# A change to a kernel

A Trainium2 kernel in Tile for eight cores. Each change is traced through the code before it is run; then its result is given, and at the end why.

## The inputs

From the reference program:

~~~python
D_MODEL = 1024
BATCH = 1
SEQ = 1024
DEPTH = 1
CHUNK = 64
Q_BLOCK = 128
HEAD_DIM = 64
H_FOX = 8
H_CHK = 8
W_FOX = H_FOX * HEAD_DIM
W_CHK = H_CHK * HEAD_DIM
LEFT_CHUNKS = 8
MAX_REL = 128
N_REL = 2 * MAX_REL + 1
N_BRANCH = 2
D_FF = 4 * D_MODEL
EPS = 1e-6
NEG = -1e30
N_IN = 3 * W_FOX + H_FOX + 3 * W_CHK + N_BRANCH * D_MODEL
SPLITS = tuple(np.cumsum([W_FOX, W_FOX, W_FOX, H_FOX, W_CHK, W_CHK, W_CHK]).tolist())
kernel_name = "hybrid_fox_chunkattn_gated_block"
_drawn_inputs = setup_float32
def setup_float32(seed: int = 0) -> dict:
    key = jax.random.key(0)
    ks = jax.random.split(key, 14)
    nrm = lambda k, shape, fan_in: jax.random.normal(k, shape, jnp.float32) * (fan_in ** -0.5)
    x = jax.random.normal(ks[0], (BATCH, SEQ, D_MODEL), jnp.float32)
    norm1 = 1.0 + 0.02 * jax.random.normal(ks[1], (DEPTH, D_MODEL), jnp.float32)
    w_in = nrm(ks[2], (DEPTH, D_MODEL, N_IN), D_MODEL)
    forget_bias = jnp.linspace(1.0, 6.0, H_FOX, dtype=jnp.float32)[None, :] + 0.1 * jax.random.normal(ks[3], (DEPTH, H_FOX), jnp.float32)
    rel_bias = 0.5 * jax.random.normal(ks[4], (DEPTH, H_CHK, N_REL), jnp.float32)
    w_branch_a = nrm(ks[5], (DEPTH, W_FOX, D_MODEL), W_FOX)
    w_branch_b = nrm(ks[6], (DEPTH, W_CHK, D_MODEL), W_CHK)
    w_out = nrm(ks[7], (DEPTH, D_MODEL, D_MODEL), D_MODEL)
    norm2 = 1.0 + 0.02 * jax.random.normal(ks[8], (DEPTH, D_MODEL), jnp.float32)
    w_up = nrm(ks[9], (DEPTH, D_MODEL, D_FF), D_MODEL)
    w_down = nrm(ks[10], (DEPTH, D_FF, D_MODEL), D_FF)
    final_norm = 1.0 + 0.02 * jax.random.normal(ks[11], (D_MODEL,), jnp.float32)
    return {"x": x, "norm1": norm1, "w_in": w_in, "forget_bias": forget_bias,
            "rel_bias": rel_bias, "w_branch_a": w_branch_a, "w_branch_b": w_branch_b,
            "w_out": w_out, "norm2": norm2, "w_up": w_up, "w_down": w_down,
            "final_norm": final_norm}
def setup_float32(seed=0):
    import zlib
    import numpy as np
    out = dict(_drawn_inputs(seed))
    spreads = {}
    factors = {'norm1': 8.0, 'norm2': 9.905, 'final_norm': 7.974}
    for name, (base, spread) in spreads.items():
        noise = np.random.default_rng([zlib.crc32(name.encode()), seed]).standard_normal(out[name].shape)
        drawn = base * np.exp(spread * noise) if base else spread * noise
        out[name] = __import__('jax').numpy.asarray(drawn.astype(out[name].dtype))
    for name, factor in factors.items():
        out[name] = (out[name] * factor).astype(out[name].dtype)
    return out
def setup_inputs():
    return {k: jnp.asarray(v).astype(jnp.bfloat16) for k, v in setup_float32(0).items()}
~~~

## The kernel

This version passes the check below.

~~~python
import concourse.bass as bass
from concourse import mybir
from concourse.libnrt import PhysicalAddress, get_dma_mask_from_physical, logical_to_physical_core_id
BF = mybir.dt.bfloat16
F32 = mybir.dt.float32
HF = mybir.dt.float16
ACT = mybir.ActivationFunctionType
ALU = mybir.AluOpType
AX = mybir.AxisListType
NEG = -1e30
GROUPS = [list(range(8))]
EPS = 1e-6
def input_shard_spec():
    eight = ("core_a", "core_b", "hbm")
    return {
        "x": (None, eight, None),
        "forget_bias": (None, eight),
        "rel_bias": (None, eight, None),
    }
def kernel(tc, ins, outs):
    with tc.manual_schedule():
        body(tc, ins, outs)
def body(tc, ins, outs):
    nc = tc.nc
    P = 128
    x = ins["x"][0]
    w_in = ins["w_in"][0]
    out = outs[0][0]
    def after(a, b):
        tc.add_manual_dep(a.ins, b.ins.name, mybir.DependencyInfo(mybir.DependencyClass.Sync, mybir.DependencyReason.DATA),
                          reason="load pacing")
    with (
        tc.sbuf_pool(name="const", bufs=1) as cp,
        tc.sbuf_pool(name="wts", bufs=1) as wp,
        tc.sbuf_pool(name="act", bufs=1) as ap_,
        tc.sbuf_pool(name="wk", bufs=2) as wk,
        tc.psum_pool(name="ps", bufs=1) as pp,
        tc.tile_pool(name="dram", bufs=1, space=bass.MemoryType.DRAM) as dp,
    ):
        nbufs = {"A": 3, "B": 2}
        def bank(tag, dt=F32):
            return pp.tile([P, 512 if dt == F32 else 1024], dt, name="b" + tag, tag=tag, bufs=nbufs.get(tag, 1))
        xo = ap_.tile([P, 1024], BF, name="xo")
        nc.sync.dma_start(out=xo[:], in_=x)
        rb = cp.tile([1, 384], BF, name="rb")
        nc.scalar.dma_start(out=rb[:, 0:257], in_=ins["rel_bias"][0])
        nr1 = cp.tile([P, P], BF, name="nr1", tag="nr1")
        nr2 = cp.tile([8, P], BF, name="nr2")
        nc.scalar.dma_start(out=nr1[0:8, :], in_=ins["norm1"][0].rearrange("(k p) -> k p", p=P))
        nc.scalar.preload_act_table_set("natural_log_exp_and_others")
        epsb = cp.tile([P, 1], F32, name="epsb")
        nc.vector.memset(epsb[:], EPS)
        pid = nc.sync.partition_id()
        wq = wp.tile([P, 8, 256], BF, name="wq", tag="wq")
        wv = wp.tile([P, 8, 129], BF, name="wv")
        w_in_r = w_in.rearrange("(k p) n -> p k n", p=P)
        def wq_load(t, g, off):
            return nc.sync.dma_start(out=t[:, :, 64 * g:64 * g + 64], in_=w_in_r[:, :, bass.ds(pid * 64 + off, 64)])
        for g, off in enumerate((0, 1544, 512, 2056)):
            wq_load(wq, g, off)
        ident = cp.tile([P, P], BF, name="ident")
        nc.gpsimd.memset(ident[:], 0.0)
        nc.gpsimd.affine_select(out=ident[:], in_=ident[:], compare_op=ALU.not_equal, fill=1.0,
                                base=0, pattern=[[-1, P]], channel_multiplier=1)
        identh = cp.tile([P, P], HF, name="identh", tag="idh")
        nc.gpsimd.tensor_copy(out=identh[:], in_=ident[:])
        xT = [wp.tile([P, 2, 8, 256], HF, name=f"xT{h}", tag=f"g2{h}") for h in range(2)]
        scope = tc.collective(replica_groups=GROUPS, shared_outs=[t[:] for t in xT], sems=4)
        cc = scope.__enter__()
        a0 = cp.tile([P, P], BF, name="a0")
        a1 = cp.tile([P, P], BF, name="a1")
        def hankel(v):
            return bass.AP(tensor=v.tensor, offset=v.offset, ap=[[1, P], [1, P]])
        rbd = dp.tile([1, 384], BF, name="rbd")
        nc.gpsimd.dma_start(out=a0[:], in_=hankel(ins["rel_bias"][0, 0:1, 1:2]))
        fb = cp.tile([P, 1], BF, name="fb")
        nc.gpsimd.dma_start(out=fb[:], in_=ins["forget_bias"][0:1, 0:1].to_broadcast([P, 1]))
        b256 = cp.tile([P, 1], BF, name="b256")
        def pe_warm(n, tag="E"):
            pw = bank(tag)
            for _ in range(n):
                nc.tensor.matmul(pw[:, 0:128], lhsT=ident[:], rhs=ident[:], start=True, stop=True)
        pe_warm(24)
        gT = cp.tile([P, 16], F32, name="gT")
        def norm_t(i, t):
            pg = bank("D", BF)
            nc.tensor.transpose(pg[:, 0:8], t, ident[0:8, 0:8])
            nc.vector.tensor_copy(out=gT[:, 8 * i:8 * i + 8], in_=pg[:, 0:8])
        def xk(k, b0, nb):
            return xT[k // 4][:, k // 2 % 2, b0:b0 + nb, k % 2 * P:k % 2 * P + P]
        junk = wk.tile([P, 1024], BF, name="junk", bufs=1)
        ss = wk.tile([P, 2], F32, name="ss", bufs=1)
        rstd = wk.tile([P, 1], F32, name="rstd", bufs=1)
        xn = wk.tile([P, 1024], HF, name="xn", tag="pT", bufs=3)
        xm = ap_.tile([P, 4, 256], HF, name="xm")
        nc.scalar.activation(out=junk[:, 0:512], in_=xo[:, 0:512], func=ACT.Square, accum_out=ss[:, 0:1])
        nc.vector.tensor_tensor_reduce(out=junk[:, 512:1024], in0=xo[:, 512:1024], in1=xo[:, 512:1024], scale=1.0 / 1024, scalar=EPS,
                                       op0=ALU.mult, op1=ALU.add, accum_out=ss[:, 1:2])
        nc.vector.tensor_copy(out=rb[:, 257:384], in_=rb[:, 256:257].to_broadcast([1, 127]))
        norm_t(0, nr1[0:8, :])
        pe_warm(6)
        nc.scalar.activation(out=rstd[:], in_=ss[:, 0:1], func=ACT.Ln, scale=1.0 / 1024, bias=ss[:, 1:2])
        nc.scalar.activation(out=rstd[:], in_=rstd[:], func=ACT.Exp, scale=-0.5)
        nc.scalar.dma_start(out=rbd[:], in_=rb[:])
        for c in (slice(0, 256), slice(256, 1024)):
            nc.vector.tensor_scalar(out=xn[:, c], in0=xo[:, c], scalar1=rstd[:], scalar2=None, op0=ALU.mult)
        incs = []
        for c in range(4):
            if c % 2 == 0:
                pt = bank("A", HF)
            else:
                pe_warm(4)
            for kk in range(2):
                k = 2 * c + kk
                nc.tensor.transpose(pt[:, k % 4 * P:k % 4 * P + P], xn[:, k * P:k * P + P], identh[:])
            src = pt[:, c % 2 * 256:c % 2 * 256 + 256].rearrange("p (k t) -> p k t", k=2)
            dst = xm[:, c, :].rearrange("p (k t) -> p k t", k=2)
            if c % 2 == 0:
                nc.vector.tensor_tensor(out=dst, in0=src, in1=gT[:, 2 * c:2 * c + 2].unsqueeze(2).to_broadcast([P, 2, P]), op=ALU.mult)
            else:
                for kk in range(2):
                    xlast = nc.scalar.activation(out=dst[:, kk], in_=src[:, kk], func=ACT.Copy, scale=gT[:, 2 * c + kk:2 * c + kk + 1])
            incs.append(cc.remote_dma_broadcast_einops(xT[c // 2][:, c % 2], xm[:, c, :], remote_sem=cc.sems[c], repeat="R p f -> S p R f"))
        for c in range(4):
            cc.wait_inc(cc.sems[c], incs[c], acquire=[xT[c // 2][:, c % 2]])
        scope.__exit__(None, None, None)
        nc.gpsimd.dma_start(out=b256[96:97, :], in_=ins["rel_bias"][0, 0:1, 256:257])
        nc.scalar.dma_start(out=a1[:], in_=hankel(rbd[0:1, 129:130]))
        nc.scalar.dma_start(out=nr2[:], in_=ins["norm2"][0].rearrange("(k p) -> k p", p=P))
        after(wq_load(wv, 0, 1024), xlast)
        wq_load(wv, 1, 2568)
        with nc.allow_non_contiguous_dma(reason="forget column"):
            nc.sync.dma_start(out=wv[:, :, 128:129], in_=w_in_r[:, :, bass.ds(pid + 1536, 1)])
        wg = wp.tile([P, 8, 256], BF, name="wg", tag="wg")
        for g in range(2):
            nc.sync.dma_start(out=wg[:, :, 128 * g:128 * g + 128], in_=w_in_r[:, :, bass.ds(pid * 128 + 3080 + 1024 * g, 128)])
        QA = ap_.tile([P, 1024], HF, name="QA", tag="QA")
        KA = ap_.tile([P, 1024], HF, name="KA", tag="KA")
        QC = ap_.tile([P, 1024], HF, name="QC", tag="QC")
        KC = ap_.tile([P, 1024], HF, name="KC", tag="KC")
        V = ap_.tile([P, 8, 2, 65], BF, name="V")
        for t in (KC, QC):
            nc.gpsimd.memset(t[64:128, :], 0.0)
        nc.gpsimd.memset(KC[64:65, :], -64.0)
        halves = [t[96:98, :].rearrange("p (b h t) -> p b h t", b=8, h=2) for t in (KC, QC)]
        nc.gpsimd.memset(halves[0][:, :, 0, :], -65504.0)
        nc.gpsimd.memset(halves[1][:, :, 1, :], 65504.0)
        nc.gpsimd.memset(KC[96:97, :], 1.0)
        nc.gpsimd.tensor_copy(out=QC[96:97, :], in_=b256[96:97, :].to_broadcast([1, 1024]))
        nc.gpsimd.memset(a0[0:64, 0:64], NEG)
        anti = cp.tile([P, P], BF, name="anti")
        nc.gpsimd.memset(anti[:], 0.0)
        nc.gpsimd.affine_select(out=anti[:], in_=anti[:], compare_op=ALU.not_equal, fill=1.0,
                                base=-127, pattern=[[1, P]], channel_multiplier=1)
        nc.gpsimd.memset(V[:, :, :, 64:65], 1.0)
        for t in (QA, KA):
            nc.gpsimd.memset(t[64:128, :], 0.0)
        nc.gpsimd.memset(KA[64:65, :], -64.0)
        nc.gpsimd.memset(QA[96:98, :], -64.0)
        mcau = cp.tile([P, P], BF, name="mcau")
        nc.gpsimd.memset(mcau[:], 0.0)
        nc.gpsimd.affine_select(out=mcau[:], in_=mcau[:], compare_op=ALU.is_ge, fill=NEG,
                                base=0, pattern=[[-1, P]], channel_multiplier=1)
        tri = cp.tile([P, P], F32, name="tri")
        nc.gpsimd.memset(tri[:], 1.0)
        nc.gpsimd.affine_select(out=tri[:], in_=tri[:], compare_op=ALU.is_ge, fill=0.0,
                                base=0, pattern=[[1, P]], channel_multiplier=-1)
        onesf = cp.tile([P, P], F32, name="onesf")
        nc.gpsimd.memset(onesf[:], 1.0)
        identf = cp.tile([P, P], F32, name="identf")
        nc.gpsimd.tensor_copy(out=identf[:], in_=ident[:])
        ident2 = cp.tile([P, P], BF, name="ident2")
        nc.gpsimd.tensor_scalar(out=ident2[:], in0=ident[:], scalar1=2.0, scalar2=None, op0=ALU.mult)
        spair = cp.tile([P, P], F32, name="spair")
        for h in range(2):
            nc.gpsimd.tensor_tensor(out=spair[:, 64 * h:64 * h + 64], in0=identf[:, 0:64], in1=identf[:, 64:128], op=ALU.add)
        squad = cp.tile([P, P], F32, name="squad")
        for h in range(4):
            nc.gpsimd.tensor_tensor(out=squad[:, 32 * h:32 * h + 32], in0=spair[:, 0:32], in1=spair[:, 32:64], op=ALU.add)
        spairb = cp.tile([P, P], BF, name="spairb", tag="idh")
        squadb = cp.tile([P, P], BF, name="squadb", tag="nr1")
        nc.gpsimd.tensor_copy(out=spairb[:], in_=spair[:])
        nc.gpsimd.tensor_copy(out=squadb[:], in_=squad[:])
        fcol = wk.tile([P, 8], F32, name="fcol", bufs=1)
        vg = {}
        def vgroup(b0, tag):
            nb = min(3, 8 - b0)
            vg[b0] = pv = bank(tag)
            for j in range(nb):
                for k in range(8):
                    nc.tensor.matmul(pv[:, j * 129:j * 129 + 129], lhsT=xk(k, b0 + j, 1).squeeze(1),
                                     rhs=wv[:, k, :], start=(k == 0), stop=(k == 7))
        def vevict(b0):
            nb = min(3, 8 - b0)
            v3 = vg[b0][:, 0:nb * 129].rearrange("p (b c) -> p b c", c=129)
            nc.scalar.copy(out=V[:, b0:b0 + nb, :, 0:64], in_=v3[:, :, 0:128].rearrange("p b (h c) -> p b h c", h=2))
            nc.vector.tensor_scalar(out=fcol[:, b0:b0 + nb], in0=v3[:, :, 128], scalar1=fb[:], scalar2=None, op0=ALU.add)
        def qk_evict(typ, th):
            pq, pk = pqk[th]
            Q, K = (QA, KA) if typ == 0 else (QC, KC)
            s = slice(512 * th, 512 * th + 512)
            r = slice(64 * typ, 64 * typ + 64)
            nc.vector.tensor_copy(out=K[0:64, s], in_=pk[r, :])
            nc.scalar.activation(out=Q[0:64, s], in_=pq[r, :], func=ACT.Copy, scale=0.125)
        pe_warm(14)
        pqk = [(bank("A"), bank("A")), (bank("B"), bank("B"))]
        for c in range(4):
            for th in range(2):
                for k in (2 * c, 2 * c + 1):
                    for t, o in zip(pqk[th], (0, 128)):
                        nc.tensor.matmul(t[:], lhsT=wq[:, k, o:o + 128], rhs=xk(k, 4 * th, 4), start=(k == 0), stop=(k == 7))
        bnat = cp.tile([P, 256], BF, name="bnat")
        pbn = bank("D")
        for n, t in enumerate((a0, a1)):
            nc.tensor.matmul(pbn[:, P * n:P * n + P], lhsT=t[:], rhs=anti[:], start=True, stop=True)
        qk_evict(1, 0)
        nc.vector.tensor_copy(out=bnat[:], in_=pbn[:, 0:256])
        lab = wk.tile([P, 8], F32, name="lab", bufs=1)
        lf = wk.tile([P, 8], F32, name="lf", bufs=1)
        lx = wk.tile([P, 8], F32, name="lx", bufs=1)
        def forget1():
            nc.vector.scalar_tensor_tensor(out=lf[:], in0=fcol[:], scalar=0.0, in1=lab[:], op0=ALU.min, op1=ALU.subtract)
            nc.vector.tensor_tensor_scan(out=lx[:], data0=onesf[:, 0:8], data1=lf[:], initial=0.0, op0=ALU.mult, op1=ALU.add)
            nc.vector.tensor_tensor(out=lx[:], in0=lx[:], in1=lf[:], op=ALU.subtract)
        def forget2():
            pl = bank("D")
            nc.tensor.matmul(pl[0:8, 0:128], lhsT=lf[:], rhs=tri[:], start=True, stop=False)
            nc.tensor.matmul(pl[0:8, 0:128], lhsT=lx[:], rhs=onesf[:], start=False, stop=True)
            cs = wk.tile([8, P], F32, name="cs", bufs=1)
            cpc = wk.tile([8, 2, P], HF, name="cpc", bufs=1)
            nc.vector.tensor_scalar(out=cs[:], in0=pl[0:8, 0:128], scalar1=1.0 / 64, scalar2=None, op0=ALU.mult)
            nc.gpsimd.tensor_copy(out=cpc[:, 0, :], in_=cs[:])
            nc.gpsimd.tensor_tensor(out=cpc[:, 1, :], in0=cs[:], in1=cpc[:, 0, :], op=ALU.subtract)
            for i in range(2):
                nc.gpsimd.dma_start(out=KA[96 + i:97 + i, :].rearrange("o (b t) -> o b t", b=8), in_=cpc[:, i, :])
        wab = [wp.tile([P, 8, 512], BF, name=f"wab{h}", tag=f"g4{h}") for h in range(2)]
        wu = wp.tile([P, 8, 4096], BF, name="wu")
        wu_r = ins["w_up"][0].rearrange("(k p) n -> p k n", p=P)
        wd_r = ins["w_down"][0].rearrange("(k p) n -> p k n", p=P)
        wd = [None] * 8
        loads = []
        def load(o, i, dep=None):
            d = nc.sync.dma_start(out=o, in_=i)
            if len(loads) >= 3:
                after(d, loads[-3])
            if dep is not None:
                after(d, dep)
            loads.append(d)
        for b, n in enumerate(("w_branch_b", "w_branch_a")):
            for g in range(2):
                load(wab[1 - b][64 * g:64 * g + 64], ins[n][0].rearrange("(r p) n -> p r n", p=64)[:, :, 512 * g:512 * g + 512])
        def load_wu(c, dep=None):
            for h in range(2):
                load(wu[:, 4 * h:4 * h + 4, 512 * c:512 * c + 512], wu_r[:, 4 * h:4 * h + 4, 512 * c:512 * c + 512], dep)
        wo = wp.tile([P, 8, 1024], BF, name="wo", tag="g3")
        wo_r = ins["w_out"][0].rearrange("(k p) n -> p k n", p=P)
        gsrc = [ap_.tile([P, 8, P], BF, name=f"gsrc{g}", tag=f"gsrc{g}") for g in range(2)]
        gq = []
        def gate_unit(g, th):
            box = {}
            def mm(k):
                if k == 0:
                    box["p"] = bank("E")
                nc.tensor.matmul(box["p"][:], lhsT=wg[:, k, 128 * g:128 * g + 128], rhs=xk(k, 4 * th, 4),
                                 start=(k == 0), stop=(k == 7))
            def ev():
                nc.scalar.activation(out=gsrc[g][:, 4 * th:4 * th + 4, :],
                                     in_=box["p"][:].rearrange("p (s t) -> p s t", s=4), func=ACT.Tanh, scale=0.5)
            gq.extend([(lambda k=k: mm(k), ev if k == 7 else None) for k in range(8)])
        for g in (1, 0):
            for th in range(2):
                gate_unit(g, th)
        oT = [ap_.tile([P, 8, P], BF, name=f"oT{t}", tag=f"oT{t}") for t in range(2)]
        on = [ap_.tile([P, 8, 64], BF, name=f"on{t}") for t in range(2)]
        oall = [ap_.tile([P, 8, P], BF, name=f"oall{t}") for t in range(2)]
        gall = [ap_.tile([P, 8, P], BF, name=f"gall{g}") for g in range(2)]
        steps = [[(1, 0), (1, 1)], [(1, 2)], [(1, 3)], [(1, 4)], [(1, 5)], [(1, 6)], [(1, 7)],
                 [(0, 7)], [(0, 6)], [(0, 5)], [(0, 4)], [(0, 2), (0, 3)], [(0, 0), (0, 1)]]
        S = len(steps)
        state = {}
        def pack(s):
            banks = []
            for n, (typ, i) in enumerate(steps[s]):
                js = list(range(i + 1)) if typ == 0 else list(range(i, max(0, i - 4) - 1, -1))
                if not banks or len(banks[-1]) + len(js) > 4:
                    banks.append([])
                for j in js:
                    if len(banks[-1]) == 4:
                        banks.append([])
                    banks[-1].append((n, typ, i, j))
            return banks
        def score(d, typ, i, j, transposed):
            Q, K = (QA, KA) if typ == 0 else (QC, KC)
            qs, ks = slice(i * P, i * P + P), slice(j * P, j * P + P)
            extra = None
            kr = 98
            if typ == 0:
                if j == i:
                    extra = (mcau, ident)
            elif j >= i - 1:
                kr = 96
                extra = (anti, a0 if j == i else a1)
            elif j > i - 4:
                kr = 97
            l, r = (K[0:kr, ks], Q[0:kr, qs]) if transposed else (Q[0:kr, qs], K[0:kr, ks])
            extra = extra if transposed else None
            nc.tensor.matmul(d, lhsT=l, rhs=r, start=True, stop=extra is None)
            if extra is not None:
                nc.tensor.matmul(d, lhsT=extra[0][:], rhs=extra[1][:], start=False, stop=True)
        def nat(s):
            mx = wk.tile([P, 4], BF, name="mx", bufs=3)
            segs = []
            for pc in pack(s):
                sn = bank("A")
                for b, (n, typ, i, j) in enumerate(pc):
                    score(sn[:, b * P:b * P + P], typ, i, j, False)
                for n in sorted({e[0] for e in pc}):
                    mine = [(b, e) for b, e in enumerate(pc) if e[0] == n]
                    typ, i = mine[0][1][1:3]
                    if typ == 1:
                        add = [b for b, e in mine if e[3] >= i - 1]
                    else:
                        add = [b for b, e in mine if e[3] == i]
                    rest = [b for b, e in mine if b not in add]
                    for cs, m in ((rest, None), (add, mcau if typ == 0 else bnat)):
                        if cs:
                            segs.append((n, sn[:, cs[0] * P:(cs[-1] + 1) * P], m))
            for n in range(len(steps[s])):
                mine = [e for e in segs if e[0] == n]
                mp = wk.tile([P, 4], BF, name="mp", bufs=4) if len(mine) > 1 else None
                for e, (_, src, m) in enumerate(mine):
                    dst = mx[:, n:n + 1] if mp is None else mp[:, e:e + 1]
                    if m is None:
                        nc.vector.tensor_reduce(out=dst, in_=src, axis=AX.X, op=ALU.max)
                    else:
                        w = src.shape[-1]
                        nc.vector.tensor_tensor_reduce(out=junk[:, 0:w], in0=src, in1=m[:, 0:w], scale=1.0, scalar=-3.0e38,
                                                       op0=ALU.add, op1=ALU.max, accum_out=dst)
                if mp is not None:
                    nc.vector.tensor_reduce(out=mx[:, n:n + 1], in_=mp[:, 0:len(mine)], axis=AX.X, op=ALU.max)
            state[s] = mx
        def pmax(s, tag="D", eng="act"):
            its = steps[s]
            typ, i0 = its[0]
            Q = QA if typ == 0 else QC
            pm = bank(tag)
            for n in range(len(its)):
                nc.tensor.matmul(pm[:, n * P:n * P + P], lhsT=state[s][:, n:n + 1].to_broadcast([P, P]), rhs=ident[:], start=True, stop=True)
            w = len(its) * P
            if eng == "dve":
                nc.vector.tensor_scalar(out=Q[64:65, i0 * P:i0 * P + w], in0=pm[64:65, 0:w], scalar1=1.0 / 64, scalar2=None, op0=ALU.mult)
            else:
                nc.scalar.activation(out=Q[64:65, i0 * P:i0 * P + w], in_=pm[64:65, 0:w], func=ACT.Copy, scale=1.0 / 64)
        def st(s):
            pT = wk.tile([P, 1024], BF, name="pT", tag="pT", bufs=3)
            for a, pc in enumerate(pack(s)):
                sp = bank("B")
                for b, (n, typ, i, j) in enumerate(pc):
                    score(sp[:, b * P:b * P + P], typ, i, j, True)
                nc.scalar.activation(out=pT[:, 4 * a * P:(4 * a + len(pc)) * P], in_=sp[:, 0:len(pc) * P], func=ACT.Exp)
            state[s] = pT
        groups = {}
        def av(s):
            flat = [(4 * a + b, e) for a, pc in enumerate(pack(s)) for b, e in enumerate(pc)]
            for n, (typ, i) in enumerate(steps[s]):
                lo, cnt = (2 * (i // 2), 2) if typ == 0 and i < 4 else (4 * (i // 4), 4)
                g = (typ, lo)
                if g not in groups:
                    if lo == 0 and typ == 0:
                        groups[g] = [groups[0, 2][0], 0]
                    else:
                        groups[g] = [bank("A" if cnt == 2 else "C"), 0]
                pc = groups[g][0]
                mine = [(c, e[3]) for c, e in flat if e[0] == n]
                for b, (c, j) in enumerate(mine):
                    nc.tensor.matmul(pc[:, (i % 4) * 65:(i % 4) * 65 + 65], lhsT=state[s][:, c * P:c * P + P], rhs=V[:, j, typ, :],
                                     start=(b == 0), stop=(b == len(mine) - 1))
                groups[g][1] += 1
                if groups[g][1] == cnt:
                    c3 = pc[:, lo % 4 * 65:(lo % 4 + cnt) * 65].rearrange("p (i c) -> p i c", c=65)
                    rc = wk.tile([P, 4], F32, name="rc")
                    nc.vector.reciprocal(out=rc[:, 0:cnt], in_=c3[:, :, 64])
                    nc.vector.tensor_tensor(out=on[typ][:, lo:lo + cnt, :], in0=c3[:, :, 0:64],
                                            in1=rc[:, 0:cnt].unsqueeze(2).to_broadcast([P, cnt, 64]), op=ALU.mult)
        def otr(typ, h4, tag, n=4, eng=nc.scalar.copy):
            pt = bank(tag, BF)
            for b in range(n):
                for d in range(2):
                    nc.tensor.transpose(pt[64 * d:64 * d + 64, b * P:(b + 1) * P], on[typ][:, h4 + b, :], ident[:])
            return eng(out=oT[typ][:, h4:h4 + n, :].rearrange("p a b -> p (a b)"), in_=pt[:, 0:P * n])
        for k in range(0, 8, 2):
            load(wo[:, k:k + 2, :], wo_r[:, k:k + 2, :])
        for c in range(5):
            load_wu(c)
        done = []
        def settle():
            while done:
                done.pop(0)()
        def fill(n):
            for _ in range(n):
                if gq:
                    mm, ev = gq.pop(0)
                    settle()
                    mm()
                    if ev is not None:
                        done.append(ev)
        scope = tc.collective(replica_groups=GROUPS, shared_outs=[oall[0][:], oall[1][:], gall[0][:], gall[1][:]], sems=4)
        cc = scope.__enter__()
        incs = {}
        def send(n, dst, src):
            incs[n] = cc.remote_dma_broadcast_einops(dst[:], src[:], remote_sem=cc.sems[n], rearrange="R p S f -> S p R f")
        fills = {3: 3, 4: 3, 5: 2, 6: 3, 7: 3, 8: 2, 9: 4, 10: 4, 11: 3, 12: 2}
        for s in range(S):
            if s == 5:
                pmax(s - 1, eng="dve")
            nat(s)
            if 1 <= s <= 2:
                pmax(s - 1)
            if s == 0:
                qk_evict(0, 0)
                vgroup(0, "E")
                qk_evict(1, 1)
            if s == 1:
                vgroup(3, "C")
            if s == 2:
                vgroup(6, "E")
            if s >= 3 and s != 5:
                pmax(s - 1)
            if s == 3:
                nc.scalar.activation(out=lab[:], in_=lab[:], func=ACT.Ln, bias=1.0)
            fill(fills.get(s, 0))
            settle()
            if s == 0:
                qk_evict(0, 1)
                vevict(0)
            if s == 1:
                vevict(3)
            if s == 2:
                vevict(6)
                nc.scalar.activation(out=lab[:], in_=fcol[:], func=ACT.Abs)
            if s in (7, 9):
                otr(1, {7: 0, 9: 4}[s], "D", eng=nc.vector.tensor_copy)
            if s == 3:
                forget1()
            if s >= 1:
                st(s - 1)
            if s == 2:
                nc.scalar.activation(out=lab[:], in_=lab[:], func=ACT.Exp, scale=-1.0)
            if s == 9:
                send(1, oall[1], oT[1])
                send(3, gall[1], gsrc[1])
            if s == 4:
                nc.scalar.preload_act_table_set("exp_and_others")
            if s == S - 1:
                pmax(s, eng="dve")
                fill(2)
            if s >= 2:
                av(s - 2)
            if s == 3:
                forget2()
            if s == 10:
                norm_t(1, nr2[:])
        tmb = ap_.tile([P, 2, 4, P], BF, name="tmb", tag="R")
        def branch_pair(b, n, ps, col):
            for r in range(8):
                for g in range(2):
                    nc.tensor.matmul(ps[g][:, col:col + P], lhsT=wab[b][64 * g:64 * g + 64, r, n * P:n * P + P],
                                     rhs=oall[b][64 * g:64 * g + 64, r, :], start=(r == 0), stop=(r == 7))
        st(S - 1)
        av(S - 2)
        fill(99)
        settle()
        send(2, gall[0], gsrc[0])
        otr(0, 4, "A")
        otr(0, 2, "A", 2)
        av(S - 1)
        cc.wait_inc(cc.sems[1], incs[1], acquire=[oall[1][:]])
        cc.wait_inc(cc.sems[3], incs[3], acquire=[gall[1][:]])
        pb = [bank("D"), bank("C")]
        branch_pair(1, 0, pb, 0)
        ocopy = otr(0, 0, "A", 2)
        send(0, oall[0], oT[0])
        cc.wait_inc(cc.sems[2], incs[2], acquire=[gall[0][:]])
        cc.wait_inc(cc.sems[0], incs[0], acquire=[oall[0][:]])
        scope.__exit__(None, None, None)
        for n in (1, 2, 3):
            branch_pair(1, n, pb, n * P)
        GR = ((0, 64), (64, 32), (96, 32))
        pxs = [bank("B"), bank("B")]
        KO = (0, 1, 4, 5, 2, 3, 6, 7)
        def cols(g):
            return (slice(0, 512), slice(0, 256), slice(256, 512))[g]
        def rowmm(p, g, lhs, rhs, **kw):
            nt = GR[g][1]
            for d in range(128 // nt):
                nc.tensor.matmul(p[nt * d:nt * d + nt, :], lhsT=lhs, rhs=rhs(slice(8 * nt * d, 8 * nt * d + 8 * nt)), **kw)
        def resid(hf):
            for g in ((0,), (1, 2))[hf]:
                o, nt = GR[g]
                rowmm(pxs[hf][:, cols(g)], g, ident2[:, o:o + nt], lambda c: xo[:, c], start=(g < 2), stop=False)
        resid(0)
        for g in range(2):
            nc.vector.scalar_tensor_tensor(out=tmb[:, g], in0=gall[1][:, 4 * g:4 * g + 4, :], scalar=1.0,
                                           in1=pb[g][:].rearrange("p (n t) -> p n t", n=4), op0=ALU.add, op1=ALU.mult)
        for c in range(5, 8):
            load_wu(c, ocopy)
        mT = ap_.tile([P, 2, 2, 2, P], BF, name="mT", tag="KA")
        x1 = [ap_.tile([P, 512], F32, name=f"x1{h}", tag=f"gsrc{h}") for h in range(2)]
        x1b = ap_.tile([P, 2, 512], BF, name="x1b", tag="QA")
        hT = ap_.tile([P, 2, 8, 64], BF, name="hT", tag="KC")
        aT = [wp.tile([P, 32, 64], BF, name=f"aT{h}", tag=("wq", "wg")[h]) for h in range(2)]
        gf = [cp.tile([P, 512], BF, name="gfa"), cp.tile([P, 256], BF, name="gfq")]
        for t, nt in zip(gf, (64, 32)):
            w = 8 * nt
            for d in range(128 // nt):
                nc.scalar.dma_start(out=t[nt * d:nt * d + nt, :], in_=ins["final_norm"][w * d:w * d + w].unsqueeze(0).to_broadcast([nt, w]))
        tma = ap_.tile([P, 2, 2, 2, P], BF, name="tma", tag="QC")
        for q, tags in enumerate(("AA", "AC")):
            pa = [bank(t) for t in tags]
            for j in range(2):
                branch_pair(0, 2 * q + j, pa, j * P)
            for g in range(2):
                nc.vector.scalar_tensor_tensor(out=tma[:, q, g], in0=gall[0][:, 4 * g + 2 * q:4 * g + 2 * q + 2, :], scalar=1.0,
                                               in1=pa[g][:, 0:256].rearrange("p (n t) -> p n t", n=2), op0=ALU.add, op1=ALU.mult)
            nc.vector.tensor_tensor(out=mT[:, q], in0=tma[:, q], in1=tmb[:, :, 2 * q:2 * q + 2, :], op=ALU.add)
        ssx = wk.tile([P, 3], F32, name="ssx", bufs=1)
        vv = wk.tile([P, 3], F32, name="vv", bufs=1)
        ms = wk.tile([P, 3], F32, name="ms", bufs=1)
        nlv = wk.tile([P, 3], F32, name="nlv", bufs=1)
        def wout(hf, k):
            for g in ((0,), (1, 2))[hf]:
                o, nt = GR[g]
                rowmm(pxs[hf][:, cols(g)], g, mT[:, k // 2 % 2, k // 4, k % 2, o:o + nt], lambda c: wo[:, k, c], start=False, stop=(k == KO[-1] and g != 1))
        def xb(hf):
            nc.scalar.activation(out=x1b[:, hf, :], in_=pxs[hf][:], func=ACT.Copy, scale=0.5)
        def xf(hf):
            nc.vector.tensor_scalar(out=x1[hf][:], in0=pxs[hf][:], scalar1=0.5, scalar2=None, op0=ALU.mult)
        def htr(hf):
            pt = bank("D", BF)
            for c in range(4):
                nc.tensor.transpose(pt[:, c * P:(c + 1) * P], x1b[:, hf, c * P:(c + 1) * P], ident[:])
            if hf == 0:
                nc.vector.tensor_tensor(out=hT[:, 0].rearrange("p (d c) t -> p c d t", d=2), in0=pt[:, 0:512].rearrange("p (c d t) -> p c d t", c=4, d=2),
                                        in1=gT[:, 8:16].rearrange("p (d c) -> p c d", d=2).unsqueeze(3).to_broadcast([P, 4, 2, 64]), op=ALU.mult)
            else:
                for q in range(2):
                    nc.vector.tensor_tensor(out=hT[:, 1, :, 32 * q:32 * q + 32].rearrange("p (d c) t -> p c d t", d=4),
                                            in0=pt[:, 256 * q:256 * q + 256].rearrange("p (c d t) -> p c d t", c=2, d=4),
                                            in1=gT[:, 8:16].rearrange("p (d c) -> p c d", d=4).unsqueeze(3).to_broadcast([P, 2, 4, 32]), op=ALU.mult)
        def x1sq(gs):
            for g in gs:
                nc.scalar.activation(out=junk[:, 0:8 * GR[g][1]], in_=x1[min(g, 1)][:, cols(g)], func=ACT.Square, accum_out=ssx[:, g:g + 1])
        sx = wk.tile([P, 2, 3], BF, name="sx", bufs=1)
        def x1parts():
            nc.vector.tensor_copy(out=sx[:, 0], in_=ssx[:])
            nc.vector.tensor_tensor(out=sx[:, 1], in0=ssx[:], in1=sx[:, 0], op=ALU.subtract)
        def x1norm():
            pr = bank("C")
            for c, m in ((slice(0, 1), spairb), (slice(1, 3), squadb)):
                for n in range(2):
                    nc.tensor.matmul(pr[:, c], lhsT=m[:], rhs=sx[:, n, c], start=(n == 0), stop=(n == 1))
            nc.vector.tensor_scalar(out=vv[:], in0=pr[:, 0:3], scalar1=1.0 / 1024, scalar2=EPS, op0=ALU.mult, op1=ALU.add)
            nc.vector.reciprocal(out=ms[:], in_=vv[:])
            nc.scalar.activation(out=nlv[:], in_=ms[:], func=ACT.Ln)
        def xsplit():
            for g in range(2):
                nc.vector.tensor_scalar(out=x1[g][:, cols(g)], in0=x1[g][:, cols(g)], scalar1=vv[:, g:g + 1], scalar2=None, op0=ALU.mult)
            nc.vector.tensor_scalar(out=xhl[:, 0], in0=x1[1][:, cols(2)], scalar1=vv[:, 2:3], scalar2=None, op0=ALU.mult)
            nc.vector.scalar_tensor_tensor(out=xhl[:, 1], in0=x1[1][:, cols(2)], scalar=vv[:, 2:3], in1=xhl[:, 0], op0=ALU.mult, op1=ALU.subtract)
        for h in range(8):
            wd[h] = wp.tile([P, 4, 1024], BF, name=f"wd{h}", tag=f"g{(0, 1, 2, 4)[h // 2]}{h % 2}")
            for j in range(2):
                load(wd[h][:, 2 * j:2 * j + 2], wd_r[:, 4 * h + 2 * j:4 * h + 2 * j + 2, :])
        def up1(hf, q):
            pu = bank("A")
            for m in range(8):
                ff = (8 * q + m) * P
                for k in range(8):
                    nc.tensor.matmul(pu[:, m * 64:m * 64 + 64], lhsT=wu[:, k, ff:ff + P], rhs=hT[:, hf, k, :], start=(k == 0), stop=(k == 7))
            r = wk.tile([P, 512], BF, name="rl")
            nc.scalar.activation(out=r[:], in_=pu[:], func=ACT.Relu)
            nc.vector.tensor_tensor(out=aT[hf][:, 8 * q:8 * q + 8, :].rearrange("p a b -> p (a b)"), in0=r[:], in1=r[:], op=ALU.mult)
        def up2(q):
            pu = bank("A")
            for m in range(4):
                ff = (4 * q + m) * P
                for k in range(8):
                    nc.tensor.matmul(pu[:, m * P:m * P + P], lhsT=wu[:, k, ff:ff + P], rhs=hT[:, :, k, :], start=(k == 0), stop=(k == 7))
            r = wk.tile([P, 4, 2, 64], BF, name="rl")
            nc.scalar.activation(out=r[:].rearrange("p a h t -> p (a h t)"), in_=pu[:], func=ACT.Relu)
            for hf in range(2):
                nc.vector.tensor_tensor(out=aT[hf][:, 4 * q:4 * q + 4, :], in0=r[:, :, hf, :], in1=r[:, :, hf, :], op=ALU.mult)
        resid(1)
        for k in KO[:3]:
            wout(1, k)
        for k in KO:
            wout(0, k)
        xb(0)
        for k in KO[3:5]:
            wout(1, k)
        htr(0)
        for k in KO[5:]:
            wout(1, k)
        xb(1)
        up1(0, 0)
        htr(1)
        xf(0)
        xf(1)
        up1(0, 1)
        x1sq((0,))
        up1(1, 0)
        x1sq((1, 2))
        x1parts()
        up1(1, 1)
        nc.scalar.preload_act_table_set("natural_log_exp_and_others")
        x1norm()
        xhl = ap_.tile([P, 2, 256], BF, name="xhl", tag="QA")
        up2(4)
        xsplit()
        for q in range(5, 8):
            up2(q)
        yot = ap_.tile([P, 1024], BF, name="yot", tag="oT0")
        yat = wp.tile([P, 8192], BF, name="yat", tag="g3")
        for hf in range(2):
            nc.gpsimd.memset(yat[:, 4096 * hf:4096 * hf + 4096], 0.0)
        ssf = wk.tile([P, 3], F32, name="ssf", bufs=1)
        rf = wk.tile([P, 3], F32, name="rf", bufs=1)
        pds = []
        def down(g, k):
            o, nt = GR[g]
            hf = min(g, 1)
            if k == 0:
                pds.append(bank("BBA"[g]))
                if g == 2:
                    for n in range(2):
                        nc.tensor.matmul(pds[g][:, 0:8 * nt], lhsT=ident[:], rhs=xhl[:, n], start=(n == 0), stop=False)
            rowmm(pds[g][:, 0:8 * nt], g, aT[hf][:, k, o % 64:o % 64 + nt], lambda c: wd[k // 4][:, k % 4, c],
                  start=(k == 0 and g < 2), stop=(k == 31))
        def fin1(g):
            w = 8 * GR[g][1]
            x2 = x1[min(g, 1)][:, cols(g)]
            p = pds[g][:, 0:w]
            if g < 2:
                nc.vector.tensor_tensor(out=x2, in0=p, in1=x2, op=ALU.add)
            nc.scalar.activation(out=junk[:, 0:w], in_=x2 if g < 2 else p, func=ACT.Square, scale=ms[:, g:g + 1], accum_out=ssf[:, g:g + 1])
            nc.vector.tensor_tensor(out=x2, in0=x2 if g < 2 else p, in1=gf[min(g, 1)][:], op=ALU.mult)
        def fin2(g):
            o, nt = GR[g]
            w = 8 * nt
            pr = bank("C")
            nc.tensor.matmul(pr[:, 0:1], lhsT=(spair if g == 0 else squad)[:], rhs=ssf[:, g:g + 1], start=True, stop=True)
            nc.scalar.activation(out=rf[:, g:g + 1], in_=pr[:, 0:1], func=ACT.Ln, scale=1.0 / 1024, bias=epsb[:])
            nc.scalar.activation(out=rf[:, g:g + 1], in_=rf[:, g:g + 1], func=ACT.Exp, scale=-0.5, bias=nlv[:, g:g + 1])
            return nc.vector.tensor_scalar(out=ysrc(g), in0=x1[min(g, 1)][:, cols(g)], scalar1=rf[:, g:g + 1], scalar2=None, op0=ALU.mult)
        def ysrc(g):
            o, nt = GR[g]
            return yot[:, 8 * o:8 * o + 8 * nt]
        def yall(g):
            o, nt = GR[g]
            return yat[:, 64 * o:64 * o + 64 * nt].rearrange("p (r f) -> p r f", r=8)
        def gather(cc):
            parts = ((0, slice(0, 64)), (0, slice(64, P)), (1, slice(0, P)), (2, slice(0, 64)), (2, slice(64, P)))
            for arm in tc.SwitchCoreId([mybir.EngineType.Pool, mybir.EngineType.SP, mybir.EngineType.Activation]):
                rank = arm.logical % 8
                root = logical_to_physical_core_id(arm.logical - rank, arm.node_id_4, trn_type="TRN2")
                pa = PhysicalAddress.from_phys(root, node_id=arm.node_id_4)
                mask = get_dma_mask_from_physical(arm.pa.phys, root)
                for n, (g, ps) in enumerate(parts):
                    cc.remote_dma(yall(g)[ps, rank], ysrc(g)[ps], remote_sem=cc.sems[n], pid=pa.pnc, routing_id=pa.rid, dma_engine_mask=mask)
                if rank == 0:
                    masks = [get_dma_mask_from_physical(logical_to_physical_core_id(arm.logical + r, arm.node_id_4, trn_type="TRN2"), root)
                             for r in range(8)]
                    for n, (g, ps) in enumerate(parts):
                        cc.wait_inc(cc.sems[n], sum(bin(m).count("1") for m in masks), acquire=[yall(g)[ps]])
                    store(0, range(2))
                    store(1, range(4))
                    store(2, range(4))
        def store(g, ds):
            q0, q1, q2 = nc.sync, nc.scalar, nc.gpsimd
            o, nt = GR[g]
            o_r = out.rearrange("(r t) (d f) -> d t r f", r=8, d=128 // nt)
            for d in ds:
                ((q0, q0), (q0, q1, q2, q2), (q0, q1, q1, q1))[g][d].dma_start(out=o_r[d, o:o + nt], in_=yall(g)[nt * d:nt * d + nt])
        with tc.collective(replica_groups=GROUPS, shared_outs=[yat[:]], sems=5) as cc:
            for g, lo, hi in ((0, 0, 22), (1, 0, 22), (0, 22, 32), (1, 22, 32), (2, 0, 32)):
                for k in range(lo, hi):
                    down(g, k)
                    if g == 2 and k == 1:
                        fin2(0)
                        fin1(1)
                    if g == 2 and k == 18:
                        fin2(1)
                if hi == 32 and g != 1:
                    fin1(g)
            fin2(2)
            gather(cc)
~~~

## The check

Each version is built for the chip and then run in the instruction-level simulator with its race detector on. The run must end, and the outputs must be finite and agree with the reference within bounds. A version can fail by a data race, a semaphore race, a deadlock, NaN or inf, wrong values, a read of memory that it has not written, or a refusal by the build. The simulator fills memory that was never written with NaN and refuses most reads of bytes that still belong to an earlier tile. Tile gives a tile its slot at its first write; tiles of one tag take their slots in the order in which the code first writes them, while other ready work may be reordered; a deadlock over slots is found when the kernel is built.

## Change 1, to the kernel above

~~~diff
--- before.py
+++ after.py
@@ -409,7 +409,7 @@
         incs = {}
         def send(n, dst, src):
             incs[n] = cc.remote_dma_broadcast_einops(dst[:], src[:], remote_sem=cc.sems[n], rearrange="R p S f -> S p R f")
-        fills = {3: 3, 4: 3, 5: 2, 6: 3, 7: 3, 8: 2, 9: 4, 10: 4, 11: 3, 12: 2}
+        fills = {3: 2, 4: 3, 5: 3, 6: 3, 7: 3, 8: 2, 9: 4, 10: 4, 11: 3, 12: 2}
         for s in range(S):
             if s == 5:
                 pmax(s - 1, eng="dve")
@@ -527,6 +527,7 @@
         vv = wk.tile([P, 3], F32, name="vv", bufs=1)
         ms = wk.tile([P, 3], F32, name="ms", bufs=1)
         nlv = wk.tile([P, 3], F32, name="nlv", bufs=1)
+        msq = wk.tile([P, 1], F32, name="msq", bufs=1)
         def wout(hf, k):
             for g in ((0,), (1, 2))[hf]:
                 o, nt = GR[g]
@@ -562,6 +563,7 @@
             nc.vector.tensor_scalar(out=vv[:], in0=pr[:, 0:3], scalar1=1.0 / 1024, scalar2=EPS, op0=ALU.mult, op1=ALU.add)
             nc.vector.reciprocal(out=ms[:], in_=vv[:])
             nc.scalar.activation(out=nlv[:], in_=ms[:], func=ACT.Ln)
+            nc.vector.tensor_scalar(out=msq[:], in0=ms[:, 2:3], scalar1=ms[:, 2:3], scalar2=1.0 / 1024, op0=ALU.mult, op1=ALU.mult)
         def xsplit():
             for g in range(2):
                 nc.vector.tensor_scalar(out=x1[g][:, cols(g)], in0=x1[g][:, cols(g)], scalar1=vv[:, g:g + 1], scalar2=None, op0=ALU.mult)
@@ -642,14 +644,18 @@
             p = pds[g][:, 0:w]
             if g < 2:
                 nc.vector.tensor_tensor(out=x2, in0=p, in1=x2, op=ALU.add)
-            nc.scalar.activation(out=junk[:, 0:w], in_=x2 if g < 2 else p, func=ACT.Square, scale=ms[:, g:g + 1], accum_out=ssf[:, g:g + 1])
+            if g < 2:
+                nc.scalar.activation(out=junk[:, 0:w], in_=x2, func=ACT.Square, scale=ms[:, g:g + 1], accum_out=ssf[:, g:g + 1])
+            else:
+                nc.vector.tensor_tensor_reduce(out=junk[:, 0:w], in0=p, in1=p, scale=1.0, scalar=0.0, op0=ALU.mult, op1=ALU.add,
+                                               accum_out=ssf[:, g:g + 1])
             nc.vector.tensor_tensor(out=x2, in0=x2 if g < 2 else p, in1=gf[min(g, 1)][:], op=ALU.mult)
         def fin2(g):
             o, nt = GR[g]
             w = 8 * nt
             pr = bank("C")
             nc.tensor.matmul(pr[:, 0:1], lhsT=(spair if g == 0 else squad)[:], rhs=ssf[:, g:g + 1], start=True, stop=True)
-            nc.scalar.activation(out=rf[:, g:g + 1], in_=pr[:, 0:1], func=ACT.Ln, scale=1.0 / 1024, bias=epsb[:])
+            nc.scalar.activation(out=rf[:, g:g + 1], in_=pr[:, 0:1], func=ACT.Ln, scale=1.0 / 1024 if g < 2 else msq[:], bias=epsb[:])
             nc.scalar.activation(out=rf[:, g:g + 1], in_=rf[:, g:g + 1], func=ACT.Exp, scale=-0.5, bias=nlv[:, g:g + 1])
             return nc.vector.tensor_scalar(out=ysrc(g), in0=x1[min(g, 1)][:, cols(g)], scalar1=rf[:, g:g + 1], scalar2=None, op0=ALU.mult)
         def ysrc(g):
~~~

### Trace

1. The diff, in order.
 - `fills`: step 3 goes from 3 to 2, step 5 from 2 to 3. Touches `gq`, bank E, `gsrc`.
 - New tile `msq` [P,1] F32 in `wk`, `bufs=1`, its own tag.
 - `x1norm` gains a vector `tensor_scalar` writing `msq` from `ms[:, 2:3]`.
 - `fin1(2)`: the ScalarE Square with `scale=ms` becomes a vector `tensor_tensor_reduce` with `in0=p, in1=p`, p in PSUM, writing `junk` and `ssf[:, 2:3]`.
 - `fin2`: for g = 2 the Ln scale becomes `msq[:]`.

2. Do the fills still empty `gq` correctly? `gq` has 4 units of 8 = 32 entries. Old cumulative counts after steps 3..12: 3, 6, 8, 11, 14, 16, 20, 24, 27, 29. New: 2, 5, 8, 11, and the same onwards. The first unit ends at entry 8: both versions issue it at s = 5. `ev` goes into `done`, and `settle()` follows `fill` in the same step. Unit (1,1) ends at 16 in s = 8, before `send(3, gall[1], gsrc[1])` at s = 9, unchanged.

3. Is bank E disturbed meanwhile? E has one buffer. `vgroup(6, "E")` is written at s = 2 and evicted by `vevict(6)` at s = 2; the gate's first `bank("E")` is at s = 3 in both versions. No other tag-E user lies between s = 3 and s = 5. Bank E stays open through the same steps. Within s = 5, the order is `pmax(4, "dve")`, `nat(5)`, then the fill; the third matmul there touches only E. That closes it.

4. Space: `msq` is 4 data bytes per partition, padded to at most 128 bytes by the pool rule. Growth is small.

5. Who writes `ms[:, 2:3]` before `msq` reads it? `nc.vector.reciprocal(out=ms[:], in_=vv[:])` stands above it in `x1norm`, on the same engine; Tile records the dependency. All operands are SBUF F32, partitions 0..127. `scalar1=ms[:, 2:3]` is a [P,1] pointer, `scalar2` an immediate; one pointer and one immediate is the form of `xsplit`-like instructions combined with `vv`'s immediates. Result: ms²/1024, in fp32.

6. Is `in0=p, in1=p` legal, both in PSUM? `p = pds[2][:, 0:256]`. The Trainium skill's PSUM page states that a VectorE instruction may take at most one tensor input from PSUM: given two, the second is read as zeros with no error on the chip. The existing uses of `tensor_tensor_reduce` differ: the first has `xo` twice, in SBUF; `nat` has `in0=src` in PSUM and `in1=m[:, 0:w]` in SBUF. Other two-input operations on banks likewise pair one PSUM tensor with SBUF: `fin1`'s `in0=p, in1=x2`, `branch_pair`'s `gall` with `pb`. The gate `r[:]` times `r[:]` first goes through SBUF. So this is the only instruction in the program with two PSUM tensors.

7. What follows from it? If executed as the chip does, p·0 sums to 0; `ssf[:, 2:3]` = 0, `pr` = 0, Ln gives ln(EPS), so `rf` is about 1000 times the nlv factor: the last group's output would be far off. If the builder enforces the operand rule, the kernel is refused. Whether `in0` and `in1` being one identical view exempts it is not shown; the rule counts inputs, and the listed exceptions are pointer scalars and match pairs, neither of which is this instruction.

8. Would the arithmetic otherwise hold? The old sum is Σ(p·ms)² , scaled by 1/1024. The new one is Σp², scaled by ms²/1024. `fin2` matmuls `squad` over `ssf` first, adding partitions congruent mod 32. `ms` and `msq` come from `pr`, which `squadb` made equal over those same partitions, so the scale commutes with the sum. Magnitude: column 2 of `ms` is the inverse of v, fp32 range is ample. `scalar=0.0` seeds the sum; `scale=1.0`. The algebra is sound.

9. Ordering at the end: `junk` is written by VectorE now and by ScalarE for g = 0, 1; Tile tracks that WAW. `p` is read by two vector instructions in turn after the k = 31 matmul. `ssf[:, 2:3]` is written before `fin2(2)`. `scale=msq[:]` as a [128,1] pointer for ACT is a form the ScalarE page describes, and `bias=epsb[:]` is alongside. No race appears.

10. Weighing: fills, `msq` and the scaling all close. The one standing fault is the double PSUM read. It is certain on every schedule. A build check on operands would meet it before any value exists; without one, wrong values in group 2 follow. The printed lines do not show the builder's check; since the hardware rule is violated by static operands, refusal is the leading forecast, wrong values second, and a pass remains possible if the simulator reads both inputs normally.

Verdict before the run: the build refuses it (chance of passing: 30 in 100).

### Result

The version was refused by the build.

~~~text
AssertionError: custom_op TENSOR_TENSOR_REDUCE: in0 and in1 are both PSUM; copy one to SBUF first
~~~

## Trying a fix

Step 6 found this fault: the `TENSOR_TENSOR_REDUCE` in the message is the `g == 2` arm of `fin1`, whose `in0=p, in1=p` both view bank `pds[2]`. One operand needs an SBUF copy; `x2`, F32 and overwritten next anyway, can hold it without another tile.

~~~diff
--- before.py
+++ after.py
@@ -648,5 +648,6 @@
                 nc.scalar.activation(out=junk[:, 0:w], in_=x2, func=ACT.Square, scale=ms[:, g:g + 1], accum_out=ssf[:, g:g + 1])
             else:
-                nc.vector.tensor_tensor_reduce(out=junk[:, 0:w], in0=p, in1=p, scale=1.0, scalar=0.0, op0=ALU.mult, op1=ALU.add,
+                nc.vector.tensor_copy(out=x2, in_=p)
+                nc.vector.tensor_tensor_reduce(out=junk[:, 0:w], in0=p, in1=x2, scale=1.0, scalar=0.0, op0=ALU.mult, op1=ALU.add,
                                                accum_out=ssf[:, g:g + 1])
             nc.vector.tensor_tensor(out=x2, in0=x2 if g < 2 else p, in1=gf[min(g, 1)][:], op=ALU.mult)
~~~

The reduce now takes one PSUM and one SBUF operand, as in `nat`, and the F32 copy keeps the squares. Columns 256 to 511 of `x1[1]` were last read in `xsplit`, so the copy destroys nothing needed; Tile orders the later overwrite. The patch adds no tile. What remains is `msq`: a small slot in a nearly full SBUF, and a pointer scale for Ln beside a pointer bias. Both look sound, so a pass is likely. Chance of passing: 89 in 100.

The patched version passed the check.

The run confirms the repair on values, in the simulator only and not on a chip: group 2's sum now comes from `in0=p, in1=x2`, and the `msq` scaling agrees with the reference. The patch cures the fault and keeps the change's `fills`, its `msq` scaling and its reduce on VectorE. It gives up replacing one ScalarE instruction by one reduce: VectorE also makes a copy first. No other printed line pairs two PSUM tensors.

## Why change 1 failed

A VectorE instruction may take one tensor input from PSUM, and passing one view twice still counts as two. The message refuses two PSUM inputs for this instruction, and the Trainium skill's page on PSUM gives the same limit for the engine. Before the change, the ScalarE Square protected these lines: it has a single tensor input, `p`, and its pointer `ms` lies in SBUF.

On a chip. The build refuses this version, so no program exists and nothing reaches a chip.

The trace in hindsight. The forecast of a refusal was right. Step 6 decided it, by asking where both inputs of the new reduce lie.

Two steps hold false words. Step 5 says a pointer with an immediate "is the form of `xsplit`-like instructions"; each `tensor_scalar` with a pointer in the kernel before the change has `scalar2=None`, and the `vv` one has two immediates. Step 6 says "`branch_pair`'s `gall` with `pb`"; that product is the `tmb` instruction after `resid(0)`, and `branch_pair` holds only matmuls. Step 6 also calls `r[:]` times `r[:]` the gate; `r` is the ReLU output in `up1` and `up2`, and the gate is the Tanh in `gate_unit`.

Step 10's choice of refusal over wrong values rested on an unseen builder check, which the message settles, along with step 7's doubt about one identical view. The patched version keeps the new `fills`, the pointer with an immediate in the `msq` instruction and the `msq` scale of the Ln, and its pass bears out steps 2, 5 and 8 on these.

To carry over. When a VectorE instruction takes two tensor inputs, look up the memory of both: squaring a PSUM bank by passing it as both `in0` and `in1` breaks the one-PSUM-input rule.
